# A change to a kernel

A Trainium2 kernel in Tile for eight cores. Each change is traced through the code before it is run; then its result is given, and at the end why.

## The inputs

From the reference program:

~~~python
D_MODEL = 1024
BATCH = 1
SEQ = 1024
DEPTH = 1
CHUNK = 64
Q_BLOCK = 128
DA_HEADS = 8
DA_HEAD_DIM = D_MODEL // (2 * DA_HEADS)
DA_WIDTH = DA_HEADS * 2 * DA_HEAD_DIM
ML_HEADS = 8
ML_WIDTH = D_MODEL
ML_HEAD_DIM = ML_WIDTH // ML_HEADS
CONV_K = 4
N_BUCKETS = 32
MAX_DISTANCE = 128
NORM_EPS = 1e-6
SUBLN_EPS = 1e-5
HEAD_LN_EPS = 1e-5
NEG_INF = -1e30
IN_SIZES = (DA_WIDTH, DA_WIDTH, DA_WIDTH, DA_WIDTH,
            ML_WIDTH, ML_WIDTH, ML_WIDTH, ML_WIDTH, ML_WIDTH,
            ML_HEADS, ML_HEADS, D_MODEL, D_MODEL)
D_IN = 4 * DA_WIDTH + 5 * ML_WIDTH + 2 * ML_HEADS + 2 * D_MODEL
kernel_name = "hybrid_diffattn_mlstm_gated_block"
_drawn_inputs = setup_float32
def setup_float32(seed: int = 0) -> dict:
    key = jax.random.key(0)
    ks = jax.random.split(key, 18)
    b_if = jnp.stack([
        _normal(ks[8], (DEPTH, ML_HEADS), 0.1),
        jnp.linspace(3.0, 6.0, ML_HEADS, dtype=jnp.float32)[None, :] + _normal(ks[9], (DEPTH, ML_HEADS), 0.1),
    ], axis=1)
    return {
        "x": _normal(ks[0], (BATCH, SEQ, D_MODEL), 1.0),
        "norm_w": 1.0 + _normal(ks[1], (DEPTH, D_MODEL), 0.02),
        "w_in": _normal(ks[2], (DEPTH, D_MODEL, D_IN), D_MODEL ** -0.5),
        "lam": _normal(ks[3], (DEPTH, 4, DA_HEAD_DIM), 0.1),
        "subln_w": 1.0 + _normal(ks[4], (DEPTH, 2 * DA_HEAD_DIM), 0.02),
        "rel_bias": _normal(ks[5], (N_BUCKETS, DA_HEADS), 0.1),
        "conv_w": _normal(ks[6], (DEPTH, 2, CONV_K, ML_WIDTH), CONV_K ** -0.5),
        "conv_b": _normal(ks[7], (DEPTH, 2, ML_WIDTH), 0.02),
        "b_if": b_if,
        "mh_w": 1.0 + _normal(ks[10], (DEPTH, ML_WIDTH), 0.02),
        "b_gate": _normal(ks[11], (DEPTH, 2, D_MODEL), 0.02),
        "w_pa": _normal(ks[12], (DEPTH, DA_WIDTH, D_MODEL), DA_WIDTH ** -0.5),
        "w_pm": _normal(ks[13], (DEPTH, ML_WIDTH, D_MODEL), ML_WIDTH ** -0.5),
        "w_out": _normal(ks[14], (DEPTH, D_MODEL, D_MODEL), D_MODEL ** -0.5),
        "norm_final": 1.0 + _normal(ks[15], (D_MODEL,), 0.02),
    }
def setup_float32(seed=0):
    import zlib
    import numpy as np
    out = dict(_drawn_inputs(seed))
    spreads = {}
    factors = {'norm_w': 4.098,
     'lam': 8.0,
     'subln_w': 28.683,
     'rel_bias': 3.353,
     'conv_b': 64.0,
     'mh_w': 37.419,
     'b_gate': 8.0,
     'norm_final': 8.171}
    for name, (base, spread) in spreads.items():
        noise = np.random.default_rng([zlib.crc32(name.encode()), seed]).standard_normal(out[name].shape)
        drawn = base * np.exp(spread * noise) if base else spread * noise
        out[name] = jnp.asarray(drawn.astype(out[name].dtype))
    for name, factor in factors.items():
        out[name] = (out[name] * factor).astype(out[name].dtype)
    return out
def setup_inputs():
    return {k: jnp.asarray(v).astype(jnp.bfloat16) for k, v in setup_float32(0).items()}
~~~

## The kernel

This version passes the check below.

~~~python
import math
import ml_dtypes
import numpy as np
import concourse.bass as bass
from concourse import mybir
from concourse.kernels.custom_comms.mesh import tile_mesh_allgather_device, tile_mesh_alltoall_device
ALL = ("core_a", "core_b", "hbm")
GROUPS = [list(range(8))]
BF = mybir.dt.bfloat16
F16 = mybir.dt.float16
F32 = mybir.dt.float32
ALU = mybir.AluOpType
ACT = mybir.ActivationFunctionType
AX = mybir.AxisListType
BIG = 1e30
def input_shard_spec():
    return {
        "rel_bias": (None, ALL),
        "conv_w": (None, None, None, ALL),
        "conv_b": (None, None, ALL),
        "mh_w": (None, ALL),
        "b_gate": (None, None, ALL),
    }
def _bucket(rel):
    n = abs(rel)
    b = 16 if rel > 0 else 0
    if n < 8:
        return b + n
    large = 8
    for k, edge in enumerate((12, 16, 23, 32, 46, 64, 91)):
        if n >= edge:
            large = 9 + k
    return b + min(large, 15)
def _consts():
    bf = ml_dtypes.bfloat16
    eye = np.eye(128, dtype=np.float32)
    oh = np.zeros((128, 384), np.float32)
    for j in range(384):
        oh[_bucket(j - 255), j] = 1.0
    cb = np.concatenate([eye, eye[::-1]], axis=1).astype(bf)
    tri = np.triu(np.ones((128, 128), np.float32))
    cf = np.concatenate([eye, tri, (1.0 - tri) * BIG], axis=1).astype(np.float32)
    pair = eye + np.roll(eye, 64, axis=1)
    cf = np.concatenate([cf, pair], axis=1).astype(np.float32)
    sel = np.zeros((8, 16), np.float32)
    for h in range(8):
        sel[h, h] = 1.0
        sel[h, 8 + h] = 1.0
    return cb, cf, eye.astype(np.float16), sel, oh[0:32].astype(bf)
def kernel(tc, ins, outs):
    nc = tc.nc
    out = outs[0]
    cb_np, cf_np, e16_np, sel_np, oh_np = _consts()
    d_oh = nc.inline_tensor(oh_np, name="c_oh")
    d_cb = nc.inline_tensor(cb_np, name="c_bf")
    d_cf = nc.inline_tensor(cf_np, name="c_f32")
    d_e16 = nc.inline_tensor(e16_np, name="c_e16")
    d_sel = nc.inline_tensor(sel_np, name="c_sel")
    x, w_in = ins["x"], ins["w_in"]
    import contextlib
    es = contextlib.ExitStack()
    with es:
        cp = es.enter_context(tc.sbuf_pool(name="cp", bufs=1))
        wk = es.enter_context(tc.sbuf_pool(name="wk", bufs=2))
        sm = es.enter_context(tc.sbuf_pool(name="sm", bufs=3))
        dp = es.enter_context(tc.tile_pool(name="dp", bufs=1, space=bass.MemoryType.DRAM))
        pL = es.enter_context(tc.psum_pool(name="pL", bufs=2))
        pP = es.enter_context(tc.psum_pool(name="pP", bufs=2))
        pT = es.enter_context(tc.psum_pool(name="pT", bufs=2))
        es.enter_context(tc.manual_schedule(engines={mybir.EngineType.SP}))
        xr = x[0].rearrange("(b p) d -> p b d", p=128)
        wr = w_in[0].rearrange("(k p) c -> p k c", p=128)
        xb = [cp.tile([128, 4, 1024], BF, name="xb%d" % h) for h in range(2)]
        W = {}
        for n in ("daq", "dak", "mlq", "mlk", "daz", "mlo", "mlz"):
            W[n] = cp.tile([128, 8, 128], BF, name="w_" + n, tag="w_" + n)
        wv = cp.tile([128, 8, 272], BF, name="wv")
        cb = cp.tile([128, 256], BF, name="cb")
        oh_t = cp.tile([32, 384], BF, name="oh_t")
        e16 = cp.tile([128, 128], F16, name="e16")
        cf = cp.tile([128, 512], F32, name="cf")
        ident, J, oh = cb[:, 0:128], cb[:, 128:256], oh_t[:]
        id32, tri32, nmask, pair = cf[:, 0:128], cf[:, 128:256], cf[:, 256:384], cf[:, 384:512]
        nh = cp.tile([128, 8], F32, name="nh")
        nc.gpsimd.memset(nh[:], -0.5)
        warm = cp.tile([128, 1], F32, name="warm")
        nc.gpsimd.memset(warm[:], 1.0)
        nc.gpsimd.tensor_tensor(out=warm[:], in0=warm[:], in1=nh[:, 0:1], op=ALU.pow)
        nc.sync.dma_start(out=xb[0][:, 0:1, :], in_=xr[:, 0:1, :])
        rb = cp.tile([32, 1], BF, name="rb")
        nc.scalar.dma_start(out=rb[:], in_=ins["rel_bias"][:, :])
        nc.scalar.dma_start(out=oh_t[:], in_=d_oh[:, :])
        nc.scalar.dma_start(out=e16[:], in_=d_e16[:, :])
        nc.sync.dma_start(out=xb[0][:, 1:2, :], in_=xr[:, 1:2, :])
        sv = cp.tile([22, 128], BF, name="sv")
        nc.scalar.dma_start(out=sv[0:8, :], in_=ins["norm_w"][0].rearrange("(k p) -> k p", p=128))
        nc.sync.dma_start(out=xb[0][:, 2:4, :], in_=xr[:, 2:4, :])
        nc.scalar.dma_start(out=cb[:], in_=d_cb[:, :])
        pid = nc.sync.partition_id()
        def wload(dst, sec_off):
            nc.sync.dma_start(out=dst, in_=wr[:, :, bass.ds(sec_off + pid * 128, 128)])
        wload(W["daq"][:], 0)
        wload(W["dak"][:], 1024)
        tp = pP.tile([1, 384], F32, tag="proj")
        nc.tensor.matmul(tp[:], lhsT=rb[:], rhs=oh, start=True, stop=True)
        t0 = cp.tile([1, 1], F32, name="t0")
        nc.vector.tensor_copy(out=t0[:], in_=tp[:, 0:1])
        ts = cp.tile([1, 384], BF, name="ts")
        nc.vector.tensor_scalar(out=ts[:], in0=tp[:], scalar1=t0[:, 0:1], scalar2=None, op0=ALU.subtract)
        td = dp.tile([1, 384], BF, name="td")
        wload(wv[:, :, 0:128], 2048)
        nc.sync.dma_start(out=td[:], in_=ts[:])
        wload(wv[:, :, 128:256], 6144)
        nc.sync.dma_start(out=wv[:, :, 256:272], in_=wr[:, :, 9216:9232])
        nc.sync.dma_start(out=xb[1][:, 0:2, :], in_=xr[:, 4:6, :])
        nc.sync.dma_start(out=xb[1][:, 2:4, :], in_=xr[:, 6:8, :])
        trev = cp.tile([128, 256], BF, name="trev")
        tda = td[:]
        nc.sync.dma_start(out=trev[:], in_=bass.AP(tda.tensor, tda.offset, [[1, 128], [1, 256]]))
        nc.vector.memset(trev[64:128, 192:256], -BIG)
        wload(W["daz"][:], 3072)
        nc.sync.dma_start(out=sv[8:9, :], in_=ins["subln_w"][:, :])
        nc.sync.dma_start(out=sv[9:10, :], in_=ins["mh_w"][:, :])
        nc.sync.dma_start(out=sv[10:12, :], in_=ins["b_gate"][0])
        nc.sync.dma_start(out=sv[12:20, :], in_=ins["conv_w"][0].rearrange("a j c -> (a j) c"))
        nc.sync.dma_start(out=sv[20:22, :], in_=ins["conv_b"][0])
        cbr = cp.tile([1, 128], BF, name="cbr")
        nc.sync.dma_start(out=cbr[:], in_=ins["conv_b"][0, 1:2, :])
        ones1 = cp.tile([1, 512], BF, name="ones1")
        nc.gpsimd.memset(ones1[:], 1.0)
        lamt = cp.tile([128, 256], BF, name="lamt")
        nc.sync.dma_start(out=lamt[:], in_=ins["lam"][0].rearrange("a h -> (a h)").partition_broadcast(128))
        wload(W["mlq"][:], 4096)
        nc.sync.dma_start(out=cf[:], in_=d_cf[:, :])
        selt = cp.tile([128, 16], F32, name="selt")
        nc.sync.dma_start(out=selt[:], in_=d_sel[bass.ds(pid, 1), :].broadcast_to([128, 16]))
        bif = cp.tile([128, 16], BF, name="bif")
        nc.sync.dma_start(out=bif[:], in_=ins["b_if"][0].rearrange("a h -> (a h)").partition_broadcast(128))
        wload(W["mlk"][:], 5120)
        wload(W["mlo"][:], 7168)
        wload(W["mlz"][:], 8192)
        wpa = cp.tile([128, 8, 1024], BF, name="wpa")
        wpm = cp.tile([128, 8, 1024], BF, name="wpm")
        wo = cp.tile([128, 8, 1024], BF, name="wo")
        for t, src in ((wpa, "w_pa"), (wpm, "w_pm"), (wo, "w_out")):
            nc.sync.dma_start(out=t[:], in_=ins[src][0].rearrange("(k p) c -> p k c", p=128))
        xo = cp.tile([128, 2, 512], BF, name="xo")
        nfb = cp.tile([128, 512], BF, name="nfb")
        for c2 in range(2):
            ps_ = slice(64 * c2, 64 * c2 + 64)
            cs_ = slice(512 * c2, 512 * c2 + 512)
            nc.sync.dma_start(out=nfb[ps_, :], in_=ins["norm_final"][cs_].partition_broadcast(64))
            for h in range(2):
                nc.sync.dma_start(out=xo[ps_, h, :], in_=x[0, bass.ds(h * 512 + pid * 64, 64), cs_])
        svp = pT.tile([128, 22], BF, tag="tr")
        nc.tensor.transpose(svp[:, 0:8], sv[0:8, :], ident[0:8, 0:8])
        svt = cp.tile([128, 8], F32, name="svt")
        nc.vector.tensor_copy(out=svt[:], in_=svp[:, 0:8])
        nwb = svt[:].unsqueeze(2).broadcast_to([128, 8, 128])
        xT = cp.tile([128, 8, 1024], F16, name="xT")
        ss = cp.tile([128, 8], F32, name="ss")
        rs = cp.tile([128, 8], F32, name="rs")
        def x_sq(b):
            junk = wk.tile([128, 1024], BF, tag="aT")
            nc.scalar.activation(out=junk[:], in_=xb[b // 4][:, b % 4, :], func=ACT.Square, accum_out=ss[:, b:b + 1])
            nc.gpsimd.tensor_scalar(out=rs[:, b:b + 1], in0=ss[:, b:b + 1], scalar1=1.0 / 1024, scalar2=1e-6, op0=ALU.mult, op1=ALU.add)
            nc.gpsimd.tensor_tensor(out=rs[:, b:b + 1], in0=rs[:, b:b + 1], in1=nh[:, 0:1], op=ALU.pow)
        def x_tr(b):
            xin = xb[b // 4][:, b % 4, :]
            dg = wk.tile([128, 128], F16, tag="yn")
            nc.vector.tensor_scalar(out=dg[:], in0=e16[:], scalar1=rs[:, b:b + 1], scalar2=None, op0=ALU.mult)
            tr = pL.tile([128, 8, 128], F32, tag="L", name="xt%d" % b)
            for k in range(8):
                nc.tensor.matmul(tr[:, k, :], lhsT=xin[:, k * 128:(k + 1) * 128], rhs=dg[:], start=True, stop=True)
            return tr
        def x_out(b, tr, nd):
            nc.vector.tensor_tensor(out=xT[:, 0:nd, b * 128:(b + 1) * 128], in0=tr[:, 0:nd, :], in1=nwb[:, 0:nd, :], op=ALU.mult)
            for k in range(nd, 8):
                nc.scalar.activation(out=xT[:, k, b * 128:(b + 1) * 128], in_=tr[:, k, :], func=ACT.Copy, scale=svt[:, k:k + 1])
        ET = mybir.EngineType
        def x_half(hf, nd):
            with tc.manual_schedule(engines={ET.Pool, ET.DVE, ET.Activation, ET.PE}):
                bl = list(range(4 * hf, 4 * hf + 4))
                for b in bl:
                    x_sq(b)
                trs = {bl[0]: x_tr(bl[0]), bl[1]: x_tr(bl[1])}
                for b in bl:
                    x_out(b, trs[b], nd)
                    if b + 2 in bl:
                        trs[b + 2] = x_tr(b + 2)
        x_half(0, 8)
        def projT(wt, half):
            ps = pP.tile([128, 512], F32, tag="proj")
            for k in range(8):
                nc.tensor.matmul(ps[:], lhsT=wt[:, k, :], rhs=xT[:, k, half * 512:(half + 1) * 512], start=(k == 0), stop=(k == 7))
            return ps
        HS = [slice(0, 512), slice(512, 1024)]
        qT = cp.tile([128, 1024], F16, name="qT")
        kT = cp.tile([128, 1024], F16, name="kT")
        vda = cp.tile([128, 8, 128], BF, name="vda")
        vml = cp.tile([128, 8, 129], BF, name="vml")
        nc.gpsimd.memset(vml[:, :, 128:129], 1.0)
        ifr = cp.tile([128, 8, 16], F32, name="ifr")
        def proj_qk(hf):
            ps = projT(W["daq"], hf)
            nc.scalar.mul(qT[:, HS[hf]], ps[:], 0.125)
            ps = projT(W["dak"], hf)
            nc.scalar.copy(out=kT[:, HS[hf]], in_=ps[:])
        def proj_v(hf):
            for b in range(4 * hf, 4 * hf + 4):
                ps = pP.tile([128, 272], F32, tag="proj")
                for k in range(8):
                    nc.tensor.matmul(ps[:], lhsT=xT[:, k, b * 128:(b + 1) * 128], rhs=wv[:, k, :], start=(k == 0), stop=(k == 7))
                nc.vector.tensor_copy(out=ifr[:, b, :], in_=ps[:, 256:272])
                nc.scalar.copy(out=vda[:, b, :], in_=ps[:, 0:128])
                nc.scalar.copy(out=vml[:, b, 0:128], in_=ps[:, 128:256])
        szA = cp.tile([128, 1024], BF, name="szA")
        szM = cp.tile([128, 1024], BF, name="szM")
        def silu_part(sz, wname, hf):
            ps = projT(W[wname], hf)
            th = wk.tile([128, 512], F32, tag="th")
            nc.scalar.activation(out=th[:], in_=ps[:], func=ACT.Tanh, scale=0.5)
            nc.vector.scalar_tensor_tensor(out=sz[:, HS[hf]], in0=th[:], scalar=1.0, in1=ps[:], op0=ALU.add, op1=ALU.mult)
        proj_qk(0)
        proj_v(0)
        x_half(1, 8)
        svq = pT.tile([128, 22], BF, tag="tr")
        nc.tensor.transpose(svq[:], sv[:], ident[0:22, 0:22])
        sw_ = cp.tile([128, 22], F32, name="sw_")
        nc.vector.tensor_copy(out=sw_[:], in_=svq[:])
        subw = cp.tile([128, 1], F32, name="subw")
        nc.gpsimd.tensor_scalar(out=subw[:], in0=sw_[:, 8:9], scalar1=0.4, scalar2=0.0, op0=ALU.mult, op1=ALU.add)
        mhw = cp.tile([128, 1], F32, name="mhw")
        nc.gpsimd.tensor_scalar(out=mhw[:], in0=sw_[:, 9:10], scalar1=0.25, scalar2=0.0, op0=ALU.mult, op1=ALU.add)
        hbg = cp.tile([128, 2], F32, name="hbg")
        nc.gpsimd.tensor_scalar(out=hbg[:], in0=sw_[:, 10:12], scalar1=0.5, scalar2=0.0, op0=ALU.mult, op1=ALU.add)
        lp = cp.tile([128, 2, 64], F32, name="lp")
        l4 = lamt[:].rearrange("p (a b h) -> p a b h", a=2, b=2)
        nc.vector.tensor_tensor(out=lp[:], in0=l4[:, :, 0, :], in1=l4[:, :, 1, :], op=ALU.mult)
        ls = cp.tile([128, 2], F32, name="ls")
        nc.vector.tensor_reduce(out=ls[:], in_=lp[:], axis=AX.X, op=ALU.add)
        le = cp.tile([128, 2], F32, name="le")
        nc.scalar.activation(out=le[:], in_=ls[:], func=ACT.Exp)
        nlam = cp.tile([128, 1], F32, name="nlam")
        nc.vector.scalar_tensor_tensor(out=nlam[:], in0=le[:, 1:2], scalar=0.2, in1=le[:, 0:1], op0=ALU.subtract, op1=ALU.subtract)
        yaT = cp.tile([128, 8, 128], BF, name="yaT")
        ssA = cp.tile([128, 8], F32, name="ssA")
        la = cp.tile([128, 8], F32, name="la")
        yos = {}
        def da_block(i):
            nk = (i + 1) * 128
            P, l = [], []
            if i < 4:
                L = pL.tile([128, 2, 512], F32, tag="L", name="L_%d" % i)
                Ls = [L[:, 0, :], L[:, 1, :]]
            else:
                Ls = [pL.tile([128, 1024], F32, tag="L", name="L%d_%d" % (p, i)) for p in range(2)]
            for c0 in range(0, nk, 512):
                cw = min(512, nk - c0)
                for p in range(2):
                    pr = slice(64 * p, 64 * p + 64)
                    nc.tensor.matmul(Ls[p][:, c0:c0 + cw], lhsT=qT[pr, i * 128:(i + 1) * 128], rhs=kT[pr, c0:c0 + cw], start=True, stop=False, skip_group_check=True)
            for p in range(2):
                for kb in range(max(0, i - 1), i + 1):
                    o = 128 * (kb - i + 1)
                    nc.tensor.matmul(Ls[p][:, kb * 128:(kb + 1) * 128], lhsT=J, rhs=trev[:, o:o + 128], start=False, stop=True, skip_group_check=True)
            nm = sm.tile([128, 2], F32, tag="nm")
            if i < 4:
                nc.vector.tensor_reduce(out=nm[:], in_=L[:, :, 0:nk], axis=AX.X, op=ALU.max, negate=True)
            for p in range(2):
                if i >= 4:
                    nc.vector.tensor_reduce(out=nm[:, p:p + 1], in_=Ls[p][:, 0:nk], axis=AX.X, op=ALU.max, negate=True)
                pt = wk.tile([128, 1024], BF, tag="P%d" % p)
                l1 = sm.tile([128, 1], F32, tag="l1")
                lt = la[:, i:i + 1] if p == 0 else l1[:]
                nc.scalar.activation(out=pt[:, 0:nk], in_=Ls[p][:, 0:nk], func=ACT.Exp, bias=nm[:, p:p + 1], accum_out=lt)
                P.append(pt)
                l.append(lt)
            cc = sm.tile([128, 1], F32, tag="cc")
            nc.vector.reciprocal(out=cc[:], in_=l[1])
            nc.vector.scalar_tensor_tensor(out=cc[:], in0=cc[:], scalar=nlam[:, 0:1], in1=l[0], op0=ALU.mult, op1=ALU.mult)
            at = wk.tile([128, 1024], BF, tag="attn")
            nc.vector.scalar_tensor_tensor(out=at[:, 0:nk], in0=P[1][:, 0:nk], scalar=cc[:, 0:1], in1=P[0][:, 0:nk], op0=ALU.mult, op1=ALU.add)
            tr = pT.tile([128, 8, 128], BF, tag="tr")
            for kb in range(i + 1):
                nc.tensor.transpose(tr[:, kb, :], at[:, kb * 128:(kb + 1) * 128], ident)
            aT = wk.tile([128, 8, 128], BF, tag="aT")
            nc.scalar.copy(out=aT[:, 0:i + 1, :], in_=tr[:, 0:i + 1, :])
            yo = pT.tile([128, 128], F32, tag="tr")
            for kb in range(i + 1):
                nc.tensor.matmul(yo[:], lhsT=aT[:, kb, :], rhs=vda[:, kb, :], start=(kb == 0), stop=(kb == i))
            jk = wk.tile([128, 128], BF, tag="jk")
            nc.scalar.activation(out=jk[:], in_=yo[:], func=ACT.Square, accum_out=ssA[:, i:i + 1])
            if i % 4 == 0:
                yos[i // 4] = cp.tile([128, 4, 128], F32, name="yos%d" % (i // 4), tag="yos")
            nc.scalar.copy(out=yos[i // 4][:, i % 4, :], in_=yo[:])
        def da_norm(b0, nb):
            bsl, j0 = slice(b0, b0 + nb), b0 % 4
            el = sm.tile([128, 4], F32, tag="el")
            nc.vector.scalar_tensor_tensor(out=el[:, 0:nb], in0=la[:, bsl], scalar=1.28e-3, in1=la[:, bsl], op0=ALU.mult, op1=ALU.mult)
            nc.vector.tensor_tensor(out=el[:, 0:nb], in0=el[:, 0:nb], in1=ssA[:, bsl], op=ALU.add)
            nc.vector.tensor_scalar(out=el[:, 0:nb], in0=el[:, 0:nb], scalar1=1.0 / 128, scalar2=None, op0=ALU.mult)
            nc.gpsimd.tensor_tensor(out=el[:, 0:nb], in0=el[:, 0:nb], in1=nh[:, 0:nb], op=ALU.pow)
            yt = pT.tile([128, 4, 128], BF, tag="tr")
            for j in range(nb):
                yn = wk.tile([128, 128], BF, tag="yn")
                nc.vector.tensor_scalar(out=yn[:], in0=yos[b0 // 4][:, j0 + j, :], scalar1=el[:, j:j + 1], scalar2=None, op0=ALU.mult)
                nc.tensor.transpose(yt[:, j, :], yn[:], ident)
            nc.vector.scalar_tensor_tensor(out=yaT[:, bsl, :], in0=yt[:, 0:nb, :], scalar=subw[:, 0:1], in1=szA[:, b0 * 128:(b0 + nb) * 128].rearrange("p (b t) -> p b t", t=128), op0=ALU.mult, op1=ALU.mult)
        def exchange(src, w, dt, nm):
            dst = cp.tile([128, 8, w], dt, name=nm)
            tile_mesh_alltoall_device(tc, dst[:], src, replica_groups=GROUPS, stream=nm)
            return dst
        yaR, ymR, gR = {}, {}, {}
        G = {}
        def ml_gates():
            ifb = cp.tile([128, 8, 16], F32, name="ifb")
            nc.gpsimd.tensor_tensor(out=ifb[:], in0=ifr[:], in1=bif[:].unsqueeze(1).broadcast_to([128, 8, 16]), op=ALU.add)
            nc.gpsimd.tensor_tensor(out=ifb[:], in0=ifb[:], in1=selt[:].unsqueeze(1).broadcast_to([128, 8, 16]), op=ALU.mult)
            g2 = cp.tile([128, 8, 2], F32, name="g2")
            nc.vector.tensor_reduce(out=g2[:], in_=ifb[:].rearrange("p b (g h) -> p b g h", g=2), axis=AX.X, op=ALU.add)
            ig, fg = g2[:, :, 0], g2[:, :, 1]
            ab = cp.tile([128, 8], F32, name="ab")
            nc.scalar.activation(out=ab[:], in_=fg, func=ACT.Abs)
            nc.scalar.activation(out=ab[:], in_=ab[:], func=ACT.Exp, scale=-1.0)
            nc.scalar.activation(out=ab[:], in_=ab[:], func=ACT.Ln, bias=1.0)
            lf = cp.tile([128, 8], F32, name="lf")
            nc.vector.scalar_tensor_tensor(out=lf[:], in0=fg, scalar=0.0, in1=ab[:], op0=ALU.min, op1=ALU.subtract)
            lfx = cp.tile([128, 8], F32, name="lfx")
            zz = cp.tile([128, 8], F32, name="zz")
            nc.gpsimd.memset(zz[:], 0.0)
            nc.gpsimd.memset(lfx[:, 0:1], 0.0)
            nc.vector.tensor_tensor_scan(out=lfx[:, 1:8], data0=lf[:, 0:7], data1=zz[:, 0:7], initial=0.0, op0=ALU.add, op1=ALU.add)
            ones32 = cp.tile([128, 128], F32, name="ones32")
            nc.gpsimd.memset(ones32[:], 1.0)
            Bp = pT.tile([128, 8], F32, tag="tr")
            nc.tensor.matmul(Bp[:], lhsT=tri32, rhs=lf[:], start=True, stop=False)
            nc.tensor.matmul(Bp[:], lhsT=ones32[:], rhs=lfx[:], start=False, stop=True)
            Bs = cp.tile([128, 8], F32, name="Bs")
            nc.vector.tensor_copy(out=Bs[:], in_=Bp[:])
            a_ = cp.tile([128, 8], F32, name="a_")
            nc.vector.tensor_tensor(out=a_[:], in0=ig, in1=Bs[:], op=ALU.subtract)
            ah = cp.tile([128, 3, 8], BF, name="ah")
            ar = cp.tile([128, 2, 8], F32, name="ar")
            nc.vector.tensor_copy(out=ah[:, 0, :], in_=a_[:])
            nc.vector.tensor_tensor(out=ar[:, 0, :], in0=a_[:], in1=ah[:, 0, :], op=ALU.subtract)
            nc.vector.tensor_copy(out=ah[:, 1, :], in_=ar[:, 0, :])
            nc.vector.tensor_tensor(out=ar[:, 1, :], in0=ar[:, 0, :], in1=ah[:, 1, :], op=ALU.subtract)
            nc.vector.tensor_copy(out=ah[:, 2, :], in_=ar[:, 1, :])
            G.update(Bs=Bs, a_=a_, ah=ah)
        def ml_gates2():
            Bs, a_, ah = G["Bs"], G["a_"], G["ah"]
            zb = cp.tile([128, 512], BF, name="zb")
            nc.gpsimd.memset(zb[:], 0.0)
            Mbc = cp.tile([128, 1024], F32, name="Mbc")
            for hf in range(2):
                ap_ = pL.tile([128, 4, 128], F32, tag="L", name="ap%d" % hf)
                for b in range(4):
                    for j in range(3):
                        nc.tensor.matmul(ap_[:, b, :], lhsT=ah[:, j, 4 * hf + b:4 * hf + b + 1].broadcast_to([128, 128]), rhs=ident, start=(j == 0), stop=(j == 2))
                nc.vector.tensor_tensor_scan(out=Mbc[:, HS[hf]], data0=ap_[:].rearrange("p b t -> p (b t)"), data1=zb[:], initial=(0.0 if hf == 0 else Mbc[:, 511:512]), op0=ALU.max, op1=ALU.max)
            Mr = Mbc[0:1, :]
            Mcp = pT.tile([128, 8], F32, tag="tr")
            for b in range(8):
                nc.tensor.transpose(Mcp[:, b:b + 1], Mr[:, b * 128:(b + 1) * 128], id32[0:1, 0:1])
            emt = cp.tile([128, 8], F32, name="emt")
            nc.vector.tensor_tensor(out=emt[:], in0=Mcp[:], in1=Bs[:], op=ALU.add)
            nc.scalar.activation(out=emt[:], in_=emt[:], func=ACT.Exp, scale=-1.0)
            Mb3 = Mbc[:].rearrange("p (b t) -> p b t", t=128)
            ac = cp.tile([128, 8], F32, name="ac")
            nc.gpsimd.tensor_scalar(out=ac[:], in0=a_[:], scalar1=1.0, scalar2=math.log(0.25 * 128 ** -0.5), op0=ALU.mult, op1=ALU.add)
            wsx = cp.tile([128, 8], F32, name="wsx")
            nc.gpsimd.tensor_tensor(out=wsx[:], in0=ac[:], in1=Mb3[:, :, 127], op=ALU.subtract)
            nc.scalar.activation(out=wsx[:], in_=wsx[:], func=ACT.Exp)
            dec = cp.tile([128, 8], F32, name="dec")
            nc.gpsimd.tensor_tensor(out=dec[:, 1:8], in0=Mb3[:, 0:7, 127], in1=Mb3[:, 1:8, 127], op=ALU.subtract)
            nc.scalar.activation(out=dec[:, 1:8], in_=dec[:, 1:8], func=ACT.Exp)
            Mm = cp.tile([128, 8, 128], F32, name="Mm")
            for hf in range(2):
                nc.gpsimd.tensor_tensor(out=Mm[:, 4 * hf:4 * hf + 4, :], in0=Mb3[:, 4 * hf:4 * hf + 4, :], in1=nmask.unsqueeze(1).broadcast_to([128, 4, 128]), op=ALU.add)
            G.update(emt=emt, Mb3=Mb3, ac=ac, wsx=wsx, dec=dec, Mm=Mm)
        raws = {"mlq": cp.tile([128, 1027], F32, name="rawmlq"), "mlk": cp.tile([128, 1027], F16, name="rawmlk")}
        sil = {n: cp.tile([128, 1024], BF, name="sil" + n) for n in ("mlq", "mlk")}
        for n in raws:
            nc.gpsimd.memset(raws[n][:, 0:3], 0.0)
        cdg = cp.tile([128, 4, 128], F16, name="cdg")
        for j in range(4):
            nc.vector.tensor_scalar(out=cdg[:, j, :], in0=e16[:], scalar1=sw_[:, 16 + j:17 + j], scalar2=None, op0=ALU.mult)
        def conv_silu(n, base, hf):
            raw = raws[n]
            ps = projT(W[n], hf)
            nc.scalar.copy(out=raw[:, 3 + hf * 512:3 + hf * 512 + 512], in_=ps[:])
            if n == "mlq":
                acc = wk.tile([128, 512], F32, tag="acc" + n)
                bi = 20 + (base - 12) // 4
                tap = [sw_[:, base + j:base + j + 1] for j in range(4)]
                rw = [raw[:, j + hf * 512:j + hf * 512 + 512] for j in range(4)]
                nc.vector.tensor_scalar(out=acc[:], in0=rw[3], scalar1=tap[3], scalar2=sw_[:, bi:bi + 1], op0=ALU.mult, op1=ALU.add)
                for j in range(3):
                    nc.vector.scalar_tensor_tensor(out=acc[:], in0=rw[j], scalar=tap[j], in1=acc[:], op0=ALU.mult, op1=ALU.add)
            else:
                acc = pP.tile([128, 512], F32, tag="proj")
                nc.tensor.matmul(acc[:], lhsT=cbr[:], rhs=ones1[:], start=True, stop=False)
                for j in range(4):
                    nc.tensor.matmul(acc[:], lhsT=cdg[:, j, :], rhs=raw[:, j + hf * 512:j + hf * 512 + 512], start=False, stop=(j == 3))
            th = wk.tile([128, 512], F32, tag="th")
            nc.scalar.activation(out=th[:], in_=acc[:], func=ACT.Tanh, scale=0.5)
            nc.vector.scalar_tensor_tensor(out=sil[n][:, HS[hf]], in0=th[:], scalar=1.0, in1=acc[:], op0=ALU.add, op1=ALU.mult)
        kw = cp.tile([128, 8, 128], BF, name="kw")
        qe = cp.tile([128, 8, 128], BF, name="qe")
        we = cp.tile([128, 8, 128], BF, name="we")
        sw = we
        oz = szM
        Cs = cp.tile([128, 129], F32, name="Cs")
        ymT = cp.tile([128, 8, 128], BF, name="ymT")
        carry = {}
        def ml_front(hf):
            mq, mk = sil["mlq"], sil["mlk"]
            bl = list(range(4 * hf, 4 * hf + 4))
            bsl = slice(4 * hf, 4 * hf + 4)
            Mb3 = G["Mb3"]
            for b in bl:
                if b:
                    nc.scalar.activation(out=qe[:, b, :], in_=Mb3[:, b, :], func=ACT.Exp, scale=-1.0, bias=Mb3[:, b - 1, 127:128])
                nc.scalar.activation(out=we[:, b, :], in_=G["Mm"][:, b, :], func=ACT.Exp, scale=-1.0, bias=G["ac"][:, b:b + 1])
            tr = pT.tile([128, 4, 128], BF, tag="tr")
            for j, b in enumerate(bl):
                nc.tensor.transpose(tr[:, j, :], mk[:, b * 128:(b + 1) * 128], ident)
            nc.vector.tensor_tensor(out=kw[:, bsl, :], in0=tr[:], in1=G["wsx"][:, bsl].unsqueeze(2).broadcast_to([128, 4, 128]), op=ALU.mult)
            sp = pT.tile([128, 4, 128], F32, tag="tr")
            for j, b in enumerate(bl):
                bs = slice(b * 128, (b + 1) * 128)
                nc.tensor.matmul(sp[:, j, :], lhsT=mk[:, bs], rhs=mq[:, bs], start=True, stop=True)
            nc.vector.tensor_tensor(out=sw[:, bsl, :], in0=sp[:], in1=we[:, bsl, :], op=ALU.mult)
            lo = max(1, 4 * hf)
            nc.vector.tensor_tensor(out=qe[:, lo:4 * hf + 4, :], in0=qe[:, lo:4 * hf + 4, :], in1=mq[:, lo * 128:(4 * hf + 4) * 128].rearrange("p (b t) -> p b t", t=128), op=ALU.mult)
        def ml_oz(hf):
            ps = projT(W["mlo"], hf)
            th = wk.tile([128, 512], F32, tag="th")
            nc.scalar.activation(out=th[:], in_=ps[:], func=ACT.Tanh, scale=0.5)
            silu_part(szM, "mlz", hf)
            nc.vector.scalar_tensor_tensor(out=oz[:, HS[hf]], in0=th[:], scalar=1.0, in1=szM[:, HS[hf]], op0=ALU.add, op1=ALU.mult)
        def ml_chunks(hf):
            hs = cp.tile([128, 4, 129], F32, name="hs%d" % hf, tag="hs")
            bst = cp.tile([128, 4, 6], F32, name="bst%d" % hf)
            mv = cp.tile([128, 4, 2], F32, name="mv%d" % hf)
            bsl = slice(4 * hf, 4 * hf + 4)
            for j in range(4):
                b = 4 * hf + j
                hp = pT.tile([128, 129], F32, tag="tr")
                nc.tensor.matmul(hp[:], lhsT=sw[:, b, :], rhs=vml[:, b, :], start=True, stop=(b == 0))
                if b > 0:
                    nc.tensor.matmul(hp[:], lhsT=qe[:, b, :], rhs=carry["C"][:], start=False, stop=True)
                if b < 7:
                    up = pT.tile([128, 129], F32, tag="tr")
                    nc.tensor.matmul(up[:], lhsT=kw[:, b, :], rhs=vml[:, b, :], start=True, stop=True)
                    if b == 0:
                        nc.vector.tensor_copy(out=Cs[:], in_=up[:])
                    else:
                        nc.vector.scalar_tensor_tensor(out=Cs[:], in0=Cs[:], scalar=G["dec"][:, b:b + 1], in1=up[:], op0=ALU.mult, op1=ALU.add)
                    Cb = wk.tile([128, 129], BF, tag="Cb")
                    nc.vector.tensor_copy(out=Cb[:], in_=Cs[:])
                    carry["C"] = Cb
                nc.scalar.copy(out=hs[:, j, :], in_=hp[:])
                nc.vector.bn_stats(out=bst[:, j, :], in_=hs[:, j, 0:128])
                nc.vector.bn_aggr(out=mv[:, j, :], in_=bst[:, j, :])
            d2 = cp.tile([128, 4], F32, name="d2%d" % hf)
            nc.scalar.activation(out=d2[:], in_=hs[:, :, 128], func=ACT.Abs)
            nc.vector.tensor_tensor(out=d2[:], in0=d2[:], in1=G["emt"][:, bsl], op=ALU.max)
            nc.vector.tensor_scalar(out=d2[:], in0=d2[:], scalar1=1e18, scalar2=1e-5 ** 0.5, op0=ALU.min, op1=ALU.mult)
            nc.vector.tensor_tensor(out=d2[:], in0=d2[:], in1=d2[:], op=ALU.mult)
            nc.vector.tensor_tensor(out=d2[:], in0=d2[:], in1=mv[:, :, 1], op=ALU.add)
            nc.gpsimd.tensor_tensor(out=d2[:], in0=d2[:], in1=nh[:, 0:4], op=ALU.pow)
            yt = pT.tile([128, 4, 128], BF, tag="tr")
            for j in range(4):
                hn = wk.tile([128, 128], BF, tag="yn")
                nc.vector.tensor_scalar(out=hn[:], in0=hs[:, j, 0:128], scalar1=mv[:, j, 0:1], scalar2=d2[:, j:j + 1], op0=ALU.subtract, op1=ALU.mult)
                nc.tensor.transpose(yt[:, j, :], hn[:], ident)
            nc.vector.scalar_tensor_tensor(out=ymT[:, bsl, :], in0=yt[:], scalar=mhw[:, 0:1], in1=oz[:, HS[hf]].rearrange("p (b t) -> p b t", t=128), op0=ALU.mult, op1=ALU.mult)
        def send_y(hf):
            bsl = slice(4 * hf, 4 * hf + 4)
            v = lambda t: t[:, bsl, :].rearrange("p b t -> p (b t)").rearrange("p (s r) -> p s r", r=64)
            return v
        def load_gates():
            for n, o, off in (("ga", "daq", 9232), ("gm", "dak", 10256)):
                W[n] = cp.tile([128, 8, 128], BF, name="w_" + n, tag="w_" + o)
                wload(W[n][:], off)
        def gates(hf):
            gT = cp.tile([128, 8, 128], F16, name="gT%d" % hf, tag="gT")
            for g, n in ((0, "ga"), (1, "gm")):
                ps = projT(W[n], hf)
                nc.scalar.activation(out=gT[:, :, g * 64:(g + 1) * 64], in_=ps[:].rearrange("p (s r) -> p s r", r=64), func=ACT.Tanh, scale=0.5, bias=hbg[:, g:g + 1])
            gR[hf] = exchange(gT[:], 128, F16, "gR%d" % hf)
        def out_m(hf):
            pp = pL.tile([128, 8, 64], F32, tag="L", name="pm%d" % hf)
            for c in range(8):
                for k in range(8):
                    nc.tensor.matmul(pp[:, c, :], lhsT=wpm[:, k, c * 128:(c + 1) * 128], rhs=ymR[hf][:, k, :], start=(k == 0), stop=(k == 7))
            t = wk.tile([128, 8, 64], F32, tag="accmlk")
            nc.vector.scalar_tensor_tensor(out=t[:], in0=gR[hf][:, :, 64:128], scalar=1.0, in1=pp[:], op0=ALU.add, op1=ALU.mult)
            return t
        def out_stage(hf, tm):
            ta = wk.tile([128, 8, 64], F32, tag="accmlq")
            mT = wk.tile([128, 8, 64], BF, tag="P0")
            for q in range(2):
                qs = slice(4 * q, 4 * q + 4)
                pp = pP.tile([128, 4, 64], F32, tag="proj")
                for c in range(4 * q, 4 * q + 4):
                    for k in range(8):
                        nc.tensor.matmul(pp[:, c - 4 * q, :], lhsT=wpa[:, k, c * 128:(c + 1) * 128], rhs=yaR[hf][:, k, :], start=(k == 0), stop=(k == 7))
                nc.vector.scalar_tensor_tensor(out=ta[:, qs, :], in0=gR[hf][:, qs, 0:64], scalar=1.0, in1=pp[:], op0=ALU.add, op1=ALU.mult)
                nc.vector.tensor_tensor(out=mT[:, qs, :], in0=ta[:, qs, :], in1=tm[:, qs, :], op=ALU.add)
            po = pL.tile([128, 512], F32, tag="L", name="po%d" % hf)
            for k in range(8):
                for c2 in range(2):
                    nc.tensor.matmul(po[64 * c2:64 * c2 + 64, :], lhsT=mT[:, k, :], rhs=wo[:, k, HS[c2]], start=(k == 0), stop=(k == 7))
            hres = wk.tile([128, 512], F32, tag="tmq")
            fs = sm.tile([128, 2], F32, tag="fs")
            jf = wk.tile([128, 512], BF, tag="aT")
            fp = pT.tile([128, 1], F32, tag="tr")
            QS = [slice(0, 256), slice(256, 512)]
            for q in range(2):
                nc.vector.scalar_tensor_tensor(out=hres[:, QS[q]], in0=po[:, QS[q]], scalar=0.5, in1=xo[:, hf, QS[q]], op0=ALU.mult, op1=ALU.add)
                nc.scalar.activation(out=jf[:, QS[q]], in_=hres[:, QS[q]], func=ACT.Square, accum_out=fs[:, q:q + 1])
                nc.tensor.matmul(fp[:], lhsT=pair, rhs=fs[:, q:q + 1], start=(q == 0), stop=(q == 1))
            f2 = sm.tile([128, 1], F32, tag="f2")
            nc.vector.tensor_scalar(out=f2[:], in0=fp[:], scalar1=1.0 / 1024, scalar2=1e-6, op0=ALU.mult, op1=ALU.add)
            nc.gpsimd.tensor_tensor(out=f2[:], in0=f2[:], in1=nh[:, 0:1], op=ALU.pow)
            orow = out[0, HS[hf], :].rearrange("(R r) c -> r R c", r=64)
            for q in range(2):
                ob = wk.tile([128, 256], BF, tag="attn")
                nc.vector.scalar_tensor_tensor(out=ob[:], in0=hres[:, QS[q]], scalar=f2[:, 0:1], in1=nfb[:, QS[q]], op0=ALU.mult, op1=ALU.mult)
                oall = cp.tile([128, 8, 256], BF, name="oall%d%d" % (hf, q), tag="xb%d" % ((hf + q) % 2))
                tile_mesh_allgather_device(tc, oall[:], ob[:], "R p f -> S p R f", replica_groups=GROUPS, stream="o%d%d" % (hf, q))
                for c2 in range(2):
                    co = 512 * c2 + 256 * q
                    (nc.sync if c2 == 0 else nc.scalar).dma_start(out=orow[:, :, co:co + 256], in_=oall[64 * c2:64 * c2 + 64, :, :])
        silu_part(szA, "daz", 0)
        da_block(0)
        da_block(1)
        proj_v(1)
        ml_gates()
        da_block(2)
        conv_silu("mlk", 16, 0)
        conv_silu("mlq", 12, 0)
        da_block(3)
        ml_gates2()
        da_norm(0, 4)
        yaR[0] = exchange(send_y(0)(yaT), 64, BF, "yaR0")
        ml_front(0)
        proj_qk(1)
        load_gates()
        ml_oz(0)
        ml_chunks(0)
        ymR[0] = exchange(send_y(0)(ymT), 64, BF, "ymR0")
        da_block(4)
        silu_part(szA, "daz", 1)
        conv_silu("mlk", 16, 1)
        conv_silu("mlq", 12, 1)
        da_block(5)
        ml_oz(1)
        ml_front(1)
        da_block(6)
        ml_chunks(1)
        ymR[1] = exchange(send_y(1)(ymT), 64, BF, "ymR1")
        da_norm(4, 3)
        da_block(7)
        da_norm(7, 1)
        yaR[1] = exchange(send_y(1)(yaT), 64, BF, "yaR1")
        gates(0)
        gates(1)
        tm = out_m(0)
        out_stage(0, tm)
        tm = out_m(1)
        out_stage(1, tm)
~~~

## The check

Each version is built for the chip and then run in the instruction-level simulator with its race detector on. The run must end, and the outputs must be finite and agree with the reference within bounds. A version can fail by a data race, a semaphore race, a deadlock, NaN or inf, wrong values, a read of memory that it has not written, or a refusal by the build. The simulator fills memory that was never written with NaN and refuses most reads of bytes that still belong to an earlier tile. Tile gives a tile its slot at its first write; tiles of one tag take their slots in the order in which the code first writes them, while other ready work may be reordered; a deadlock over slots is found when the kernel is built.

## Change 1, to the kernel above

~~~diff
--- before.py
+++ after.py
@@ -72,7 +72,7 @@
         wr = w_in[0].rearrange("(k p) c -> p k c", p=128)
         xb = [cp.tile([128, 4, 1024], BF, name="xb%d" % h) for h in range(2)]
         W = {}
-        for n in ("daq", "dak", "mlq", "mlk", "daz", "mlo", "mlz"):
+        for n in ("daq", "dak", "mlq", "mlk", "daz", "mlo"):
             W[n] = cp.tile([128, 8, 128], BF, name="w_" + n, tag="w_" + n)
         wv = cp.tile([128, 8, 272], BF, name="wv")
         cb = cp.tile([128, 256], BF, name="cb")
@@ -138,6 +138,7 @@
         nc.sync.dma_start(out=bif[:], in_=ins["b_if"][0].rearrange("a h -> (a h)").partition_broadcast(128))
         wload(W["mlk"][:], 5120)
         wload(W["mlo"][:], 7168)
+        W["mlz"] = cp.tile([128, 8, 128], BF, name="w_mlz", tag="w_mlz")
         wload(W["mlz"][:], 8192)
         wpa = cp.tile([128, 8, 1024], BF, name="wpa")
         wpm = cp.tile([128, 8, 1024], BF, name="wpm")
@@ -178,15 +179,28 @@
             for k in range(nd, 8):
                 nc.scalar.activation(out=xT[:, k, b * 128:(b + 1) * 128], in_=tr[:, k, :], func=ACT.Copy, scale=svt[:, k:k + 1])
         ET = mybir.EngineType
+        wm = cp.tile([128, 512], BF, name="wm", tag="w_mlz")
+        nc.vector.memset(wm[:], 1.0)
+        wps = pT.tile([128, 512], F32, tag="tr", name="wps")
+        def pe_busy(n):
+            for _ in range(n):
+                nc.tensor.matmul(wps[:], lhsT=wm[:, 0:128], rhs=wm[:], start=True, stop=True)
         def x_half(hf, nd):
             with tc.manual_schedule(engines={ET.Pool, ET.DVE, ET.Activation, ET.PE}):
                 bl = list(range(4 * hf, 4 * hf + 4))
                 for b in bl:
                     x_sq(b)
-                trs = {bl[0]: x_tr(bl[0]), bl[1]: x_tr(bl[1])}
+                if hf == 0:
+                    pe_busy(12)
+                trs = {bl[0]: x_tr(bl[0])}
+                if hf == 0:
+                    pe_busy(2)
+                trs[bl[1]] = x_tr(bl[1])
                 for b in bl:
                     x_out(b, trs[b], nd)
                     if b + 2 in bl:
+                        if hf == 0:
+                            pe_busy(2)
                         trs[b + 2] = x_tr(b + 2)
         x_half(0, 8)
         def projT(wt, half):
@@ -202,10 +216,16 @@
         nc.gpsimd.memset(vml[:, :, 128:129], 1.0)
         ifr = cp.tile([128, 8, 16], F32, name="ifr")
         def proj_qk(hf):
-            ps = projT(W["daq"], hf)
-            nc.scalar.mul(qT[:, HS[hf]], ps[:], 0.125)
-            ps = projT(W["dak"], hf)
-            nc.scalar.copy(out=kT[:, HS[hf]], in_=ps[:])
+            for n, dst, sc in (("daq", qT, 0.125), ("dak", kT, 1.0)):
+                if hf == 0:
+                    ps = pP.tile([128, 512], F32, tag="proj")
+                    for q in range(2):
+                        cs = slice(256 * q, 256 * q + 256)
+                        for k in range(8):
+                            nc.tensor.matmul(ps[:, cs], lhsT=W[n][:, k, :], rhs=xT[:, k, cs], start=(k == 0), stop=(k == 7))
+                else:
+                    ps = projT(W[n], hf)
+                nc.scalar.mul(dst[:, HS[hf]], ps[:], sc)
         def proj_v(hf):
             for b in range(4 * hf, 4 * hf + 4):
                 ps = pP.tile([128, 272], F32, tag="proj")
@@ -447,12 +467,13 @@
             bsl = slice(4 * hf, 4 * hf + 4)
             for j in range(4):
                 b = 4 * hf + j
-                hp = pT.tile([128, 129], F32, tag="tr")
+                pr_, tg = (pT, "tr") if hf == 0 else (pL, "L")
+                hp = pr_.tile([128, 129], F32, tag=tg, name="hp%d" % b)
                 nc.tensor.matmul(hp[:], lhsT=sw[:, b, :], rhs=vml[:, b, :], start=True, stop=(b == 0))
                 if b > 0:
                     nc.tensor.matmul(hp[:], lhsT=qe[:, b, :], rhs=carry["C"][:], start=False, stop=True)
                 if b < 7:
-                    up = pT.tile([128, 129], F32, tag="tr")
+                    up = pr_.tile([128, 129], F32, tag=tg, name="up%d" % b)
                     nc.tensor.matmul(up[:], lhsT=kw[:, b, :], rhs=vml[:, b, :], start=True, stop=True)
                     if b == 0:
                         nc.vector.tensor_copy(out=Cs[:], in_=up[:])
@@ -471,7 +492,7 @@
             nc.vector.tensor_tensor(out=d2[:], in0=d2[:], in1=d2[:], op=ALU.mult)
             nc.vector.tensor_tensor(out=d2[:], in0=d2[:], in1=mv[:, :, 1], op=ALU.add)
             nc.gpsimd.tensor_tensor(out=d2[:], in0=d2[:], in1=nh[:, 0:4], op=ALU.pow)
-            yt = pT.tile([128, 4, 128], BF, tag="tr")
+            yt = pr_.tile([128, 4, 128], BF, tag=tg, name="ymt%d" % hf)
             for j in range(4):
                 hn = wk.tile([128, 128], BF, tag="yn")
                 nc.vector.tensor_scalar(out=hn[:], in0=hs[:, j, 0:128], scalar1=mv[:, j, 0:1], scalar2=d2[:, j:j + 1], op0=ALU.subtract, op1=ALU.mult)
@@ -492,7 +513,7 @@
                 nc.scalar.activation(out=gT[:, :, g * 64:(g + 1) * 64], in_=ps[:].rearrange("p (s r) -> p s r", r=64), func=ACT.Tanh, scale=0.5, bias=hbg[:, g:g + 1])
             gR[hf] = exchange(gT[:], 128, F16, "gR%d" % hf)
         def out_m(hf):
-            pp = pL.tile([128, 8, 64], F32, tag="L", name="pm%d" % hf)
+            pp = pP.tile([128, 8, 64], F32, tag="proj", name="pm%d" % hf)
             for c in range(8):
                 for k in range(8):
                     nc.tensor.matmul(pp[:, c, :], lhsT=wpm[:, k, c * 128:(c + 1) * 128], rhs=ymR[hf][:, k, :], start=(k == 0), stop=(k == 7))
@@ -504,13 +525,13 @@
             mT = wk.tile([128, 8, 64], BF, tag="P0")
             for q in range(2):
                 qs = slice(4 * q, 4 * q + 4)
-                pp = pP.tile([128, 4, 64], F32, tag="proj")
+                pp = pL.tile([128, 4, 64], F32, tag="L", name="pa%d%d" % (hf, q))
                 for c in range(4 * q, 4 * q + 4):
                     for k in range(8):
                         nc.tensor.matmul(pp[:, c - 4 * q, :], lhsT=wpa[:, k, c * 128:(c + 1) * 128], rhs=yaR[hf][:, k, :], start=(k == 0), stop=(k == 7))
                 nc.vector.scalar_tensor_tensor(out=ta[:, qs, :], in0=gR[hf][:, qs, 0:64], scalar=1.0, in1=pp[:], op0=ALU.add, op1=ALU.mult)
                 nc.vector.tensor_tensor(out=mT[:, qs, :], in0=ta[:, qs, :], in1=tm[:, qs, :], op=ALU.add)
-            po = pL.tile([128, 512], F32, tag="L", name="po%d" % hf)
+            po = pP.tile([128, 512], F32, tag="proj", name="po%d" % hf)
             for k in range(8):
                 for c2 in range(2):
                     nc.tensor.matmul(po[64 * c2:64 * c2 + 64, :], lhsT=mT[:, k, :], rhs=wo[:, k, HS[c2]], start=(k == 0), stop=(k == 7))
@@ -561,10 +582,10 @@
         ml_oz(1)
         ml_front(1)
         da_block(6)
+        da_block(7)
         ml_chunks(1)
         ymR[1] = exchange(send_y(1)(ymT), 64, BF, "ymR1")
         da_norm(4, 3)
-        da_block(7)
         da_norm(7, 1)
         yaR[1] = exchange(send_y(1)(yaT), 64, BF, "yaR1")
         gates(0)
~~~

### Trace

1. The diff, hunk by hunk.
 - "mlz" leaves the list of weight tiles made at the top.
 - `W["mlz"]` is made just before `wload(W["mlz"][:], 8192)`, in `cp`, tag `w_mlz`.
 - `wm` [128,512] BF is added under the same tag `w_mlz`, with a VectorE memset. `wps` is a PSUM tile in `pT`, tag `tr`. `pe_busy` issues matmuls from `wm` into `wps`, 12+2+2+2 of them in `x_half(0)`.
 - `proj_qk(0)` splits each projection into two 256-column groups in one `proj` tile, and the `kT` copy becomes a mul by 1.0.
 - `ml_chunks(1)` takes `hp`, `up` and `yt` from `pL`/`L`.
 - `out_m` moves to `pP`, `pa` to `pL`, `po` to `pP`.
 - `da_block(7)` moves before `ml_chunks(1)`.

2. `W["mlz"]` moved: is the name bound before each reader? It is bound before its `wload`, and its readers are `silu_part(szM, "mlz", hf)` in `ml_oz(0)` and `ml_oz(1)`, far below. The loop at the top no longer makes it, and nothing between uses it. The name is sound.

3. `wm` under `tag="w_mlz"`: how many slots are there? `cp` is opened with `bufs=1`, so there is one slot of 8*128*2 = 2048 bytes per partition. `wm` needs 512*2 = 1024 bytes, so size is no obstacle. Two tiles, `w_mlz` and `wm`, must hold that one slot one after the other.

4. Which of them is first? In code order, `wload(W["mlz"][:], 8192)` stands among the SP loads, just after `wload(W["mlo"][:], 7168)`. `nc.vector.memset(wm[:], 1.0)` stands later, after the definition of `x_out` and `ET`. A tile gets its slot at its first write, and tiles of one tag are first written in the order the code writes them. So `w_mlz` takes the slot by the DMA, and `wm`'s memset must wait until `w_mlz` is released. Moving the `tile()` call down did not change this order, because the write is still above the memset.

5. When is `w_mlz` released? After all its accessors: the load and the matmuls of `projT(W["mlz"], 0)` and `projT(W["mlz"], 1)`. The first is in `ml_oz(0)`, the last in `ml_oz(1)`, after `da_block(5)`. No other line drops it earlier.

6. Can those projections run without `wm`? `projT` reads `rhs=xT[:, k, half * 512:(half + 1) * 512]`. For half 0 that is xT columns 0..511, written by `x_out(0..3)` in `x_half(0)`. `x_out(b)` reads the tile `tr` of `x_tr(b)`, filled by PE matmuls.

7. What is the PE order in `x_half(0)`? The body is under `tc.manual_schedule(engines={ET.Pool, ET.DVE, ET.Activation, ET.PE})`, so PE follows the written order: `pe_busy(12)`, `x_tr(0)`, `pe_busy(2)`, `x_tr(1)`, then for b=0 `x_out(0)`, `pe_busy(2)`, `x_tr(2)`; for b=1 `x_out(1)`, `pe_busy(2)`, `x_tr(3)`; for b=2 and 3 only `x_out`. The first of the twelve matmuls reads `lhsT=wm[:, 0:128], rhs=wm[:]`, so it needs the memset. The Trainium skill states that MATMULs start and complete in program order on TensorE; a later `x_tr` cannot overtake them.

8. The chain put together: memset of `wm` waits for the release of `w_mlz`; the release waits for `projT(W["mlz"], 0)` and `(…, 1)`; those wait for `xT`; `xT` waits for `x_tr(0)`; `x_tr(0)` stands behind `pe_busy(12)` on PE; `pe_busy(12)` waits for the memset. This is a closed cycle over a slot. Could other ready work break it? The cycle has only data dependences, a slot wait and a manual PE order, none of which may be rearranged. Would the memset be allowed ahead because it has no input? Only if it took the slot before the load, against the first-write order. Step 4 stands.

9. `wps` in `pT`: order of first writes in `tr` is `svp`, `wps`, `svq`, then `da_block` tiles. With two slots `svp` and `wps` take one each, and `svq` follows the release of `svp` after the copy to `svt`. 512*4 = 2048 bytes is one bank. `wps` is never read, but each matmul has `start=True`, so nothing stale matters. No trouble arises from it by itself.

10. `proj_qk(0)`: group q=0 (columns 0..255) finishes k=7 before q=1 starts with `start=True` in the same bank. The clear touches bits, not data, by the PSUM page of the Trainium skill, and group 0 adds nothing later. Both groups write all 128 partitions, so the full 512 columns are written before `nc.scalar.mul`. Values stay as they were; the factor 1.0 leaves `kT` the same.

11. `ml_chunks(1)` in `pL`: slots are 4 KiB, two of them. For b=4, `hp4` and `up4` take one each; `hp5` and `up5` wait for the copy to `hs` and the update of `Cs`, whichever slot comes free first going to `hp5`; b=7 has no `up`. `ymt1` follows. Each holder's reader does not need a later holder: `hp5` needs `carry["C"]` from `up4`, already computed. `pr_` and `tg` are set in the loop and still bound after it. This closes.

12. Tail: `pm` [128,8,64] F32 is 2048 bytes, `po` 2048, both within a `proj` slot of one bank; `pa` 1024 bytes in `L`. `pm` is read into `t` before `po` of the same half is needed, and two `proj` slots serve. Total banks remain 4 + 2 + 2 = 8.

13. `da_block(7)` earlier: it reads `qT`, `kT` and `vda[:, 7, :]` from `proj_qk(1)` and `proj_v(1)`, both above. It writes `yos[1][:, 3, :]`, `la[:, 7]` and `ssA[:, 7]`; `yos[1]` was made at i=4. `da_norm(4, 3)` reads columns 4..6 only. Nothing conflicts.

14. Weighing: the only fault found is the cycle of step 8. It holds on every permitted schedule and is met while slots are being assigned, before any value is computed. The forecast is a deadlock over the `w_mlz` slot, found at the build.

Verdict before the run: it deadlocks (chance of passing: 5 in 100).

### Result

The version deadlocked.

~~~text
concourse.bass_interp.DeadlockException: Deadlock detected!
Tile oall00_1576 (needed by I-1579, InstRemoteDMABroadcastHostgenTriggerAnt from custom_comms/mesh.py::135) is waiting for a slot of tag 'xb0' of pool 'cp' (bufs=1); all of that tag's slots are held by xb0_116.
Tile oall01_1588 (needed by I-1591, InstRemoteDMABroadcastHostgenTriggerAnt from custom_comms/mesh.py::135) is waiting for a slot of tag 'xb1' of pool 'cp' (bufs=1); all of that tag's slots are held by xb1_117.
Tile wm_207 (needed by I-208, InstMemset from kernel.py::183) is waiting for a slot of tag 'w_mlz' of pool 'cp' (bufs=1); all of that tag's slots are held by w_mlz_184.
Tile w_ga_868 (needed by I-869, InstDMACopy from kernel.py::101) is waiting for a slot of tag 'w_daq' of pool 'cp' (bufs=1); all of that tag's slots are held by w_daq_118.
If the tiles on a line above must be live at the same time, raise bufs= for their tag or give some of them another tag.
Core 0, ins I-228, InstMatmult from kernel.py::187 deadlocked waiting for instruction I-208, InstMemset from kernel.py::183 to complete in instruction I-228
Core 0, ins I-229, InstMatmult from kernel.py::187 deadlocked waiting for instruction I-208, InstMemset from kernel.py::183 to complete in instruction I-229
Core 0, ins I-229, InstMatmult from kernel.py::187 deadlocked waiting for instruction I-228, InstMatmult from kernel.py::187 to start in instruction I-229
Core 0, ins I-230, InstMatmult from kernel.py::187 deadlocked waiting for instruction I-229, InstMatmult from kernel.py::187 to start in instruction I-230
Core 0, ins I-233, InstMatmult from kernel.py::187 deadlocked waiting for instruction I-208, InstMemset from kernels/t
~~~

## Trying a fix

Step 8 found this fault. The message puts it in figures: `wm_207`, needed by memset I-208, waits for tag `w_mlz` (bufs=1), held by `w_mlz_184`; matmuls I-228 and I-229 of `pe_busy` wait for I-208. A repair must put all uses of `wm` before the load.

~~~diff
--- before.py
+++ after.py
@@ -139,6 +139,4 @@
         wload(W["mlk"][:], 5120)
         wload(W["mlo"][:], 7168)
-        W["mlz"] = cp.tile([128, 8, 128], BF, name="w_mlz", tag="w_mlz")
-        wload(W["mlz"][:], 8192)
         wpa = cp.tile([128, 8, 1024], BF, name="wpa")
         wpm = cp.tile([128, 8, 1024], BF, name="wpm")
@@ -204,4 +202,6 @@
                         trs[b + 2] = x_tr(b + 2)
         x_half(0, 8)
+        W["mlz"] = cp.tile([128, 8, 128], BF, name="w_mlz", tag="w_mlz")
+        wload(W["mlz"][:], 8192)
         def projT(wt, half):
             ps = pP.tile([128, 512], F32, tag="proj")
~~~

`wm` now takes the single slot first and frees it after the last `pe_busy(2)`, which needs only loads issued earlier. The `mlz` load follows the remaining SP loads, none of which waits for it, and still precedes `ml_oz(0)`. Space is unchanged. The waits for `xb0`, `xb1` and `w_daq` should go with the cycle. The new risk is a second fault in the moved PSUM tiles or the earlier `da_block(7)`, hidden so far; their slot orders appear to close. Chance of passing: 88 in 100.

The patched version passed the check.

The run confirms that the slot cycle is gone, though the patched version was not run on a chip; no hunk was tested alone. It cures the fault for the check and keeps the shared tag. It gives up the `mlz` load's place ahead of `wpa` to `xo`. "A repair must put all uses of `wm` before the load" is too strong: a tag of its own for `wm`, or the memset above the load, would by the code also break the cycle; neither was run.

## Why change 1 failed

The deciding rule, as the description of the check gives it for Tile, is that a tile gets its slot at its first write and tiles of one tag are first written in code order. In the kernel before change 1 `w_mlz` had its tag alone, so its early load held up no other tile, and no warm-up matmul stood ahead of `x_tr(0)`.

On a chip. The build stops while the instructions are being ordered, so no program exists and nothing reaches a chip.

The trace in hindsight. The forecast was right. Steps 4 to 8 decided it, and they hold: the load stands above the memset, and the cycle closes through `xT` and the PE order. The patched version keeps every other hunk of change 1, and its run named no second fault. The doubts over `wps`, the split `proj_qk(0)`, the moved PSUM tiles and `da_block(7)` are thus settled together, for the simulator only.

To carry over. When a tile takes the tag of another tile and the tag has too few slots for both, check which is written first in the code and whether any access of the first holder depends on work that needs the later tile.
